# A change to a kernel

A Trainium2 kernel in raw Bass. Each change is traced through the code before it is run; then its result is given, and at the end why.

## The inputs

From the reference program:

~~~python
D_MODEL = 1024
BATCH = 1
SEQ = 256
DEPTH = 2
N_MIXERS = 4
F32 = jnp.float32
ROPE_THETA = 10000.0
DEEPNORM_ALPHA = (2.0 * DEPTH) ** 0.25
DEEPNORM_BETA = (8.0 * DEPTH) ** -0.25
LN_EPS = 1e-5
NEG_INF = -1e30
D_FF = ((8 * D_MODEL + 3 * 256 - 1) // (3 * 256)) * 256
RWKV_HEAD_DIM = 64
RWKV_HEADS = D_MODEL // RWKV_HEAD_DIM
RWKV_LORA_DECAY = 64
RWKV_LORA_ICLR = 64
RWKV_LORA_GATE = 128
RWKV_GN_EPS = 64e-5
GDN_HEAD_DIM = 128
GDN_HEADS = D_MODEL // GDN_HEAD_DIM
GDN_CONV = 4
GDN_CHUNK = 64
GDN_QKV = 3 * GDN_HEADS * GDN_HEAD_DIM
GDN_PROJ = 4 * GDN_HEADS * GDN_HEAD_DIM + 2 * GDN_HEADS
DIFF_HEADS = 8
DIFF_HEAD_DIM = D_MODEL // (2 * DIFF_HEADS)
ATTN_Q_BLOCK = 128
SWA_HEAD_DIM = 64
SWA_Q_HEADS = D_MODEL // SWA_HEAD_DIM
SWA_KV_HEADS = SWA_Q_HEADS // 8
SWA_WINDOW = 128
SWA_QKV = (SWA_Q_HEADS + 2 * SWA_KV_HEADS) * SWA_HEAD_DIM
N_META = 16
BLOCK = 128
SSD_HEADS = 8
SSD_HEAD_DIM = 64
SSD_D = SSD_HEADS * SSD_HEAD_DIM
SSD_GROUPS = 2
SSD_STATE = 64
def setup_inputs(seed=0):
    out = dict(first_inputs(seed))
    for name, value in second_inputs(seed + 1).items():
        if name != "x":
            out[name + "_2"] = value
    return out
def setup_inputs(seed=0):
    import zlib
    import numpy as np
    out = dict(_drawn_inputs(seed))
    spreads = {}
    factors = {'rwkv_w1': 8.0,
     'rwkv_w2': 8.0,
     'rwkv_a0': 5.752,
     'rwkv_k_k': 4.178,
     'rwkv_gn_g': 8.0,
     'rwkv_gn_b': 8.0,
     'gdn_norm_g': 8.0,
     'conv_b_2': 6.205,
     'd_skip_2': 8.0,
     'ssd_norm_g_2': 7.804,
     'fox_f_b_2': 27.984,
     'mla_q_norm_g_2': 8.0,
     'mla_kv_norm_g_2': 8.0}
    for name, (base, spread) in spreads.items():
        noise = np.random.default_rng([zlib.crc32(name.encode()), seed]).standard_normal(out[name].shape)
        drawn = base * np.exp(spread * noise) if base else spread * noise
        out[name] = jnp.asarray(drawn.astype(out[name].dtype))
    for name, factor in factors.items():
        out[name] = (out[name] * factor).astype(out[name].dtype)
    return out
~~~

## The kernel

This version passes the check below. Parts that the changes do not touch are left out, as marked.

~~~python
from contextlib import ExitStack
import numpy as np
import concourse.bass as bass
from concourse import mybir
ALU = mybir.AluOpType
ACT = mybir.ActivationFunctionType
F32 = mybir.dt.float32
F32R = mybir.dt.float32r
AX_X = mybir.AxisListType.X
P = 128
D = 1024
DT = D // P
SEQ = 256
META = 16
TALL = META + SEQ
# ... lines 16 to 18 left out
FT = FF // P
BLOCKS = 16
RING = 5
HIGHS = 3
SLOTS = 10
EPS_LN = 1e-5
# ... lines 25 to 30 stand in the diff
PIECE_SLABS = 4
ADA_SLABS = len(PIECES) * PIECE_SLABS
PROJ_SLABS = 14
def _dense(name, layer, n_tiles, k_tiles):
    return [(name, layer, n, k) for n in range(n_tiles) for k in range(k_tiles)]
def _first_four(tiles, k_tiles):
# ... lines 37 to 90 left out
STAGE_AT = [sum(STAGE_SLABS[x] for x in STAGES[:n]) for n in range(len(STAGES) + 1)]
HIGH_SLOT = {"ffn": 5, "gdn": 7, "mixer": 8}
BETA_AT = [8 * k if k < 4 else 32 + 8 * k for k in range(8)]
def _beta_and_decay(ba):
    full = np.zeros((P, P), np.float32)
    for k, at in enumerate(BETA_AT):
# ... lines 97 to 102 left out
    cols, at = {}, 0
    def add(name, n):
        nonlocal at
        cols[name] = at
        at += n
# ... lines 108 to 133 left out
def constants():
    parts, cols, at = [], {}, 0
    def add(name, a):
        nonlocal at
        a = np.asarray(a, np.float32)
        full = np.zeros((P, a.shape[1]), np.float32)
        full[: a.shape[0]] = a
        cols[name] = at
        at += a.shape[1]
        parts.append(full)
    i = np.arange(P)
    r, c = i[:, None], i[None, :]
    add("ident", r == c)
    add("ones", np.ones((P, P)))
# ... lines 148 to 154 stand in the diff
    add("mean", np.full((P, P), 1.0 / D))
    add("half_mean", np.full((P, P), 2.0 / D))
    add("sign12", np.where(np.arange(12) < 8, 1.0, -1.0)[:, None])
    add("hsel8", np.concatenate([np.repeat(np.arange(8)[None, :] == j, P, 0) for j in range(8)], 1))
    add("reset64", np.broadcast_to((np.arange(SEQ) % 64 != 0)[None, :], (P, SEQ)))
    add("half", np.stack([i < 64, i >= 64], 1))
# ... lines 161 to 165 left out
    add("sel12", np.concatenate([np.repeat(np.arange(12)[:, None] == h, P, 1) for h in range(12)], 1))
    freq = (10000.0 ** (-np.arange(0, 32, 2, dtype=np.float32) / 32)).astype(np.float32)
    ang = (freq[i % 16][:, None] * np.arange(TALL, dtype=np.float32)[None, :]).astype(np.float32)
# ... lines 169 to 178 left out
    add("later64", NEG * (s64 > t64))
    add("less_head_mean", (r == c) - (r // 64 == c // 64) / 64.0)
    cols["_all"] = at
    return cols, np.concatenate(parts, 1)
def stage_tokens(n):
    return SEQ if n < 3 or n == len(STAGES) - 1 else TALL
def after_mixer(l):
    return SEQ if l == DEPTH - 1 else TALL
class Counts:
    def __init__(self):
        self.sent, self.taken, self.last = {}, {}, None
    def sig(self, sem):
        self.sent[sem] = self.sent.get(sem, 0) + 1
        self.last = (sem, self.sent[sem])
        return sem
# ... lines 194 to 196 left out
def first_and_second_block(nc, stream, ada, params, consts, xin, cin, meta, out):
# ... lines 198 to 201 left out
    CC, _ = constants()
    nv, na, ng = nc.vector, nc.scalar, nc.gpsimd
    with ExitStack() as ctx:
# ... lines 205 to 211 left out
        tile_bytes = 4 * TALL
        ctx.enter_context(nc.sbuf_tensor("large", [P, (arena_at - ring_at) // 4 + SLOTS * DT * TALL], F32))
# ... lines 214 to 219 left out
        arena = over("arena", [P, SLOTS, DT, TALL], F32, arena_at)
        arena_parts = over("arena_parts", [P, SLOTS, DT, TALL], F32R, arena_at)
        input_parts = {n: arena_parts[:, slot_] for n, slot_ in (("low", 1), *HIGH_SLOT.items())}
        hidden_parts = {n: over(f"hidden_{n}", [P, FT, TALL], F32R, arena_at + slot_ * DT * tile_bytes)
                        for n, slot_ in (("high", 2), ("low", 6))}
        par = sb("par", [P, PC["_n"]])
        con = sb("con", [P, CC["_n"]])
        cond = sb("cond", [P, DT])
        one = sb("one", [P, 1])
# ... lines 229 to 232 left out
        small = sb("small", [P, 3, TALL])
        silu_t = sb("silu_t", [P, 2, TALL])
        XX = sb("XX", [P, 4, 2, P])
# ... lines 236 to 241 left out
        prob_even = sb("prob_even", [P, 3, TALL])[:, :, :]
        masks = prob_even.rearrange("p a t -> p (a t)")[:, 0:CC["_all"] - CC["_n"]]
        WL = sb("WL", [P, DT, 4])[:, :, :]
        bank = [ctx.enter_context(nc.psum_tensor(f"bank{b}", [P, 512], F32)) for b in range(BANKS)]
# ... lines 246 to 297 left out
        logits_masked, probs_ready, probs_turned = sem("logits_masked"), sem("probabilities_ready"), sem("probabilities_turned")
        value_ready, delta_state = sem("new_values_ready"), sem("delta_state_ready")
        XAS, US = 0, 1
        def x_sums(half, T):
            return acc[:, 0, TALL * half:TALL * half + T]
# ... lines 303 to 306 left out
        def tl(i, j, T=SEQ, t0=0):
# ... lines 308 to 310 left out
        def cm(name, w=P, off=0, rows=P, r0=0):
            return con[r0:rows, CC[name] + off:CC[name] + off + w]
        ident = cm("ident")
        def input_high(stage, k, T):
            return input_parts[stage][:, k, TALL - T:TALL]
        def input_rest(k, T):
            return input_parts["low"][:, k, TALL - T:TALL]
        def input_both(stage, k):
            return arena_parts[:, 1:HIGH_SLOT[stage] + 1:HIGH_SLOT[stage] - 1, k, META:TALL]
# ... lines 320 to 322 left out
            return hidden_parts["high"][:, f, 0:T]
        def hidden_rest(f, T):
            return hidden_parts["low"][:, f, 0:T]
        PK = (0, TALL, TALL + TALL - P)
        flat = lambda s, a, b: arena[:, s].rearrange("p j t -> p (j t)")[:, a:b]
        XD = flat(6, 0, 1536).rearrange("p (n f) -> p n f", n=3)
        FV = flat(5, 4 * TALL, 4 * TALL + 768).rearrange("p (n f) -> p n f", n=3)
        MV = flat(3, 4 * TALL, 4 * TALL + 768).rearrange("p (n f) -> p n f", n=3)
        CB = flat(9, 0, 864).rearrange("p (g f) -> p g f", g=2)
        PKT = XX[:, :, :, :].rearrange("p a b f -> p (a b f)")[:, 0:864].rearrange("p (n f) -> p n f", n=2)
        def prob(h):
            o = 8 * 432 + 3 * TALL * (h % 2)
            return (prob_even, arena[:, 2, 4:7])[h % 4] if h % 4 < 2 else spare[:, o:o + 3 * TALL].rearrange("p (i t) -> p i t", i=3)
        def least(h, i, rows):
# ... lines 337 to 343 stand in the diff
            return masks[:, CC[name] - CC["_n"]:CC[name] - CC["_n"] + w]
        GRAM = flat(3, 0, 2048).rearrange("p (g e c s f) -> p g e c s f", g=2, e=2, c=2, s=2)
        XR = XX.rearrange("p a b f -> p (a b f)").rearrange("p (g e c x f) -> p g e c x f", g=2, e=2, c=2, x=2)
        ZR = ZZ.rearrange("p a f -> p (a f)").rearrange("p (g u f) -> p g u f", g=2, u=4)
        late = con[:, CC["_late"]:CC["_n"]]
        CONDS = silu_t.rearrange("p a t -> p (a t)")[:, 0:32 * DT].rearrange("p (k m) -> p k m", k=DT)
# ... lines 350 to 368 left out
        KEYS = (XX[:, 0:2].rearrange("p n c f -> p n (c f)"), XX[:, 2:4].rearrange("p n c f -> p n (c f)"),
                ZZ.rearrange("p (n c) f -> p n (c f)", n=2), AZ.rearrange("p n c f -> p n (c f)"))
        FIRST_KEYS = XX.rearrange("p n c f -> p n (c f)")
# ... lines 372 to 380 left out
        def xview(T):
            return TALL - T
# ... lines 383 to 385 left out
        def _(sp):
# ... lines 387 to 396 left out
            sp.dma_start(ident, consts[:, 0:P]).then_inc(ident_loaded, 16)
            for a in range(HIGHS):
                ada_slab(a)
            for dst, src in ((par[:, :], params), (arena[:, XAS, :, META:TALL], xin), (arena[:, US, :, 0:META], meta)):
# ... lines 401 to 404 left out
            sp.dma_start(con[:, P:CC["_late"]], consts[:, P:CC["_late"]]).then_inc(consts_loaded, 16)
            sp.dma_start(masks, consts[:, CC["_n"]:CC["_all"]]).then_inc(masks_loaded, 16)
# ... lines 407 to 415 left out
            sp.dma_start(late, consts[:, CC["_late"]:CC["_n"]]).then_inc(late_loaded, 16)
            for s in range(PROJ_SLABS + RING, slabs):
                slab(s)
            for half in range(2):
                js = slice(4 * half, 4 * half + 4)
                sp.wait_ge(output_ready, 4 * half + 4)
                sp.dma_start(out[:, js], arena[:, US, js, META:TALL]).then_inc(stored, 16)
            sp.wait_ge(stored, 32)
        @block.tensor
        def _(eng):
# ... lines 426 to 429 left out
                r = prev[b] or "vector"
                n = pe.nth(free[r][b], 1 if prev[b] else 0)
                prev[b] = None
                return free[r][b], n
            def mm(o, l, r, start=True, stop_=True, hold=False):
                ins = nc.tensor.matmul(o, l, r, start=start, stop=stop_, skip_group_check=True)
                if owed and not hold:
                    ins.then_inc(owed.pop(0), 1)
                return ins
            def transpose_to(o, x, rows=P, hold=False):
                ins = nc.tensor.transpose(o, x, con[0:rows, CC["ident"]:CC["ident"] + rows])
                if owed and not hold:
                    ins.then_inc(owed.pop(0), 1)
                return ins
            def closing(b, reader):
                prev[b] = reader
                return full[reader][b]
            def told(b, reader):
                return full[reader][b]
# ... lines 449 to 451 left out
            def w(key):
# ... lines 453 to 455 left out
                assert M[n] == key, (M[n], key)
# ... lines 457 to 462 left out
            def split_block(key):
# ... lines 464 to 466 left out
                assert M[n] == key, (M[n], key)
# ... lines 468 to 484 left out
            def split_product(o, key, x_high, x_low, first, last, signal=None):
                w_high, w_low = split_block(key)
                by_parts(o, w_high, w_low, x_high, x_low, first, last, signal)
            def first_four(stage, tiles, T, signals):
                for b in range(4):
                    eng.wait_ge(*freed(b))
                for k in range(DT):
# ... lines 492 to 494 left out
                    for b, (w_high, w_low) in enumerate(blocks):
# ... lines 496 to 498 left out
                    for b, (w_high, w_low) in enumerate(blocks):
# ... lines 500 to 529 left out
            def shift(T):
                for b in (1, 2, 3):
                    eng.wait_ge(*freed(b))
                mm(bank[3][:, 0:T], cm("half_mean"), x_sums(0, T), True, True, hold=True).then_inc(told(3, "vector"), 1)
# ... lines 534 to 555 left out
            def norm(T):
# ... lines 557 to 561 left out
                mm(bank[4][:, 0:T], cm("mean"), tl(XAS, 7, T, t0), False, True, hold=True).then_inc(told(4, "vector"), 1)
                eng.wait_ge(squared, pe.nth(squared, 8))
                mm(bank[5][:, 0:T], cm("mean"), tl(9, 7, T), False, True, hold=True).then_inc(told(5, "vector"), 1)
# ... lines 565 to 604 left out
            def row_sums(src_slot, b, reader, sel, width, wait=None):
                eng.wait_ge(*freed(b))
                for j in range(DT):
                    m = mm(bank[b][0:width, 0:SEQ], cm(sel, width, width * j), tl(src_slot, j), j == 0,
                           j == 7, hold=j == 7)
                    if j == 7:
                        m.then_inc(told(b, reader), 1)
# ... lines 612 to 670 left out
            for k in range(8):
# ... lines 672 to 674 left out
                if k == 7:
                    m.then_inc(told(4, "scalar"), 1)
            owed.append(lerp_used)
            eng.wait_ge(lerp_ready, pe.nth(lerp_ready, 8))
            for k in range(8):
                wk = ring[:, ((at[0] - 8 + k) // BLOCKS) % RING, (at[0] - 8 + k) % BLOCKS, :]
                m = mm(bank[5][64:128, 0:SEQ], wk[:, 64:128], L[0](k), k == 0, k == 7, hold=k == 7)
                if k == 7:
                    m.then_inc(told(5, "scalar"), 1)
# ... lines 684 to 749 left out
            def turn_unit(g):
                eng.wait_ge(unit_ready[g], pe.nth(unit_ready[g]))
                for u in range(4):
                    for cc in range(2):
# ... lines 754 to 757 left out
                        if last:
                            m.then_inc(told(g, "scalar"), 1)
            def middle(g, l):
# ... lines 761 to 764 left out
                for u in range(4):
                    for cc in range(2):
# ... lines 767 to 770 left out
                        if last:
                            m.then_inc(told(g, "vector"), 1)
            def merged(g, l):
# ... lines 774 to 777 left out
                for u in range(4):
# ... lines 779 to 782 left out
                    for cc in range(2):
# ... lines 784 to 787 left out
                        if last:
                            m.then_inc(told(b, "vector"), 1)
            def solve_sides(g):
                for tau in range(2):
                    b = FACTOR_BANKS[g][tau]
                    eng.wait_ge(*freed(b))
                    for e in range(2):
                        for cc in range(2):
# ... lines 796 to 799 left out
                            if last:
                                m.then_inc(told(b, "scalar"), 1)
            def solve(g):
                for tau in range(2):
                    b = FACTOR_BANKS[g][tau]
                    eng.wait_ge(sides_ready, pe.nth(sides_ready))
                    for e in range(2):
                        for cc in range(2):
# ... lines 808 to 811 left out
                            if last:
                                m.then_inc(told(b, "scalar"), 1)
# ... lines 814 to 881 left out
            def less_mean(q):
# ... lines 883 to 885 left out
                m.then_inc(told(q, "scalar"), 1)
# ... lines 887 to 912 left out
            for j in range(DT):
# ... lines 914 to 917 left out
                for c in (1, 2, 3):
                    for e in range(2):
# ... lines 920 to 923 left out
                        if last:
                            m.then_inc(told(b, "vector"), 1)
# ... lines 926 to 954 left out
            def gate_rows():
                eng.wait_ge(a2p, pe.nth(a2p))
                for n, (row, c) in enumerate(((0, 0), (0, 1), (4, 0), (4, 1), (5, 0), (5, 1))):
                    m = transpose_to(bank[4][:, 8 * n:8 * n + 8], arena[0:8, 9, row, P * c:P * c + P], rows=8,
                                     hold=n == 5)
                    if n == 5:
                        m.then_inc(told(4, "vector"), 1)
# ... lines 962 to 985 left out
            for p in range(2):
# ... lines 987 to 989 left out
                for hb in range(4):
                    for cc in range(2):
# ... lines 992 to 994 left out
                        if last:
                            m.then_inc(told(4, "scalar"), 1)
                for g in range(2):
                    for u in range(4):
                        h, tau = 4 * p + 2 * g + u // 2, u % 2
                        for cc in range(2):
# ... lines 1001 to 1004 left out
                            if last:
                                m.then_inc(told(2 + g, "vector"), 1)
# ... lines 1007 to 1013 left out
                for hb in range(4):
# ... lines 1015 to 1017 left out
                    if hb % 2:
                        m.then_inc(told(b, "scalar"), 1)
# ... lines 1020 to 1035 left out
                for g in range(2):
                    b = 4 + g
                    for u in range(4):
                        for cc in range(2):
# ... lines 1040 to 1042 left out
                            if last:
                                m.then_inc(told(b, "vector"), 1)
                for g in range(2):
                    for u in range(4):
                        for cc in range(2):
# ... lines 1048 to 1050 left out
                            if last:
                                m.then_inc(told(6 + cc, "scalar"), 1)
                for c in range(4):
                    tau, cc = c // 2, c % 2
                    rows, ts = half_rows(cc), slice(64 * c, 64 * c + 64)
                    if c:
# ... lines 1057 to 1059 left out
                        for hb in range(4):
                            m = mm(bank[0][rows, P * hb:P * hb + P], DKEY[:, cc, hb, tau], DSTATE[:, hb], True, True,
                                   hold=hb == 3)
                            if hb == 3:
                                m.then_inc(told(0, "vector"), 1)
# ... lines 1065 to 1071 left out
                    if c < 3:
                        for hb in range(4):
                            m = mm(bank[2][:, P * hb:P * hb + P], DTOK[rows, 2, hb, tau], DNEW[rows, hb, tau], True, True,
                                   hold=hb == 3)
                            if hb == 3:
                                m.then_inc(told(2, "vector"), 1)
# ... lines 1078 to 1082 left out
                    if p and c in (1, 2):
                        eng.wait_ge(head_squared, pe.nth(head_squared))
                        pair_sums(US, c - 1, 5 + c, META)
            for q in (2, 3):
                eng.wait_ge(head_squared, pe.nth(head_squared))
                pair_sums(US, q, 2 + q, META)
# ... lines 1089 to 1092 left out
            T = TALL
            UA = lambda k: tl(US, k, T)
            QT = ((0, 128), (128, 128), (256, 16))
            def by_packed(o, lhs, rhs, hold):
                for i, (s0, sn) in enumerate(QT):
                    m = mm(o[:, s0:T], lhs(i, sn), rhs[0:sn, PK[i]:PK[i] + T - s0], i == 0, i == 2, hold=hold and i == 2)
                return m
            def mixer(l):
                first_four("mixer", [("mix_in", l, n) for n in range(4)], T, [told(b, "vector") for b in B4])
# ... lines 1102 to 1104 left out
                for k in range(8):
                    c = slice(12 * k, 12 * k + 12)
                    by_parts(bank[4][0:12, 0:T], w_high[:, c], w_low[:, c], input_high("mixer", k, T),
                             input_rest(k, T), k == 0, k == 7, told(4, "scalar"))
# ... lines 1109 to 1115 left out
                for k in range(2):
                    m = mm(bank[4][:, 0:T], cm("ones"), tl(6, k, T), k == 0, k == 1, hold=k)
                    if k:
                        m.then_inc(told(4, "vector"), 1)
                mm(bank[5][:, 0:T], cm("ones"), tl(6, 2, T), True, True, hold=True).then_inc(told(5, "vector"), 1)
# ... lines 1121 to 1128 left out
                for i, (s0, sn) in enumerate(QT):
                    for n, row in enumerate((4, 5)):
                        o = 24 * i + 12 * n
                        m = transpose_to(bank[6][0:sn, o:o + 12], arena[0:12, 9, row, s0:s0 + sn], rows=12,
                                         hold=i == 2 and n)
                        if i == 2 and n:
                            m.then_inc(told(6, "vector"), 1)
                eng.wait_ge(a2p, pe.nth(a2p))
                eng.wait_ge(v2p, pe.nth(v2p))
                for i, (s0, sn) in enumerate(QT):
                    b = (2, 3, 6)[i]
                    eng.wait_ge(*freed(b))
                    for j in range(4):
                        m = transpose_to(bank[b][0:sn, P * j:P * j + P], tl(2, j, T)[:, s0:s0 + sn], hold=j == 3)
                        if j == 3:
                            m.then_inc(closing(b, "vector"), 1)
                for i, (s0, sn) in enumerate(QT):
                    b = (7, 0, 1)[i]
                    eng.wait_ge(*freed(b))
                    for n, (s, j) in enumerate(((4, 2), (4, 3), (5, 2), (5, 3))):
                        m = transpose_to(bank[b][0:sn, P * n:P * n + P], tl(s, j, T)[:, s0:s0 + sn], hold=n == 3)
                        if n == 3:
                            m.then_inc(closing(b, "scalar"), 1)
                for g in range(2):
                    for i, (s0, sn) in enumerate(QT):
# ... lines 1154 to 1156 left out
                        m = mm(bank[b][0:sn, o:o + T - s0], tl(8, 4 + g, T)[:, s0:s0 + sn],
                               tl(2, 5, T)[:, s0:T], True, True, hold=i != 1)
                        if i != 1:
                            m.then_inc(closing(b, "vector"), 1)
                def running_sum(h):
# ... lines 1162 to 1166 left out
                    mm(bank[b][:, 0:T], cm("sel12", P, P * h), arena[:, 9, 5, 0:T], True, True,
                       hold=True).then_inc(told(b, "vector"), 1)
                def state_space(j):
# ... lines 1170 to 1172 left out
                    eng.wait_ge(decayed, pe.nth(decayed))
                    for i, (s0, sn) in enumerate(QT):
                        for e in range(2):
                            h, last = 2 * j + e, i == 2 and e
                            m = mm(bank[b][64 * e:64 * e + 64, s0:T], XD[0:sn, i, 64 * h:64 * h + 64],
                                   EE[0:sn, h, PK[i]:PK[i] + T - s0], i == 0, i == 2, hold=last)
# ... lines 1179 to 1185 stand in the diff
                            h, rows = 2 * p + e, half_rows(e)
                            mm(to(e), tl(7, h, T)[rows, q0:kn], tl(4 if h < 4 else 5, h % 4 // 2, T)[rows, 0:kn], True, False)
                        for e in range(2):
                            h = 2 * p + e
                            if h < 4:
                                m = mm(to(e), cm("sel12", qn, P * (8 + h)), arena[:, 9, 6, 0:kn], False, True, hold=i)
                            else:
                                m = mm(to(e), tl(8, h - 4, T)[:, q0:kn], tl(4, 7, T)[:, 0:kn], False, True, hold=i)
                            if i:
                                m.then_inc(told(2 * e + i // 2, "vector"), 1)
# ... lines 1196 to 1218 stand in the diff
                    running_sum(h)
                for b in range(4):
                    eng.wait_ge(*freed(b))
                logits(0)
                running_sum(4)
# ... lines 1224 to 1236 left out
                for p in range(4):
                    for e in range(2):
                        turned(2 * p + e)
                    if p == 1:
                        eng.wait_ge(a2p, pe.nth(a2p))
                        for g, b in enumerate(SSD_SUM_BANKS):
# ... lines 1243 to 1278 left out
        def _(eng):
# ... lines 1280 to 1303 left out
            def weights_high(q):
# ... lines 1305 to 1308 left out
                act(high[:, q % HIGHS], ring[:, s % RING], ACT.Copy).then_inc(a.sig(high_ready), 1)
            def scaled(a_slab):
                at = a_slab % HIGHS
                eng.wait_ge(ada_loaded[at], 16 * (a_slab // HIGHS + 1))
                for half in range(2):
# ... lines 1314 to 1318 left out
                    act(to, ada_ring[:, at, half], ACT.Copy, scale=cond[:, k:k + 1]).then_inc(a.sig(ada_scaled), 1)
            def piece_rows(n):
# ... lines 1321 to 1323 left out
                act(acc[:, n % 2, 0:512], bank[6][:, :], ACT.Copy).then_inc(a.sig(rows_ready), 1)
# ... lines 1325 to 1341 left out
            def ffn(n, T):
                q0 = STAGE_AT[n]
                weights_high(q0 + 2)
                weights_high(q0 + 3)
                for f in range(FT):
                    eng.wait_ge(gate_full, a.nth(gate_full))
                    two_halves = f >= 2 and T == SEQ
                    if two_halves:
                        act(HALF[:, 0], bank[2 * (f % 3)][:, 0:T], ACT.Copy).then_inc(a.sig(half_out), 1)
# ... lines 1351 to 1355 left out
                    if two_halves:
                        eng.wait_ge(up_full, full_up)
                        act(HALF[:, 1], bank[2 * (f % 3) + 1][:, 0:T], ACT.Copy).then_inc(a.sig(half_out), 1)
# ... lines 1359 to 1382 left out
            act(small[64:128, 0, 0:SEQ], bank[5][64:128, 0:SEQ], ACT.Copy).then_inc(a.sig(a2p), 1)
# ... lines 1384 to 1403 left out
            for n in range(8):
                b = B4[n % 4]
                eng.wait_ge(full_for_scalar[b], a.nth(full_for_scalar[b]))
                act(tl(7, n), bank[b][:, 0:SEQ], ACT.Copy).then_inc(a.sig(free["scalar"][b]), 1)
# ... lines 1408 to 1415 left out
            for n in range(8):
                b = B4[n % 4]
                eng.wait_ge(full_for_scalar[b], a.nth(full_for_scalar[b]))
                act(tl(8, n), bank[b][:, 0:SEQ], ACT.Copy).then_inc(a.sig(free["scalar"][b]), 1)
# ... lines 1420 to 1425 left out
            act(small[0:16, 1, 0:SEQ], bank[5][0:16, 0:SEQ], ACT.Copy).then_inc(a.sig(a2p), 1)
# ... lines 1427 to 1438 left out
            for i in range(DT // 2):
                for g in range(2):
                    for tau in range(2):
                        b = 4 + tau
                        eng.wait_ge(full_for_scalar[b], a.nth(full_for_scalar[b]))
                        act(TOKENS[g][:, tau], bank[b][:, 0:384].rearrange("p (n f) -> p n f", n=3), ACT.Copy).then_inc(a.sig(astep), 1)
                        act(SIDES[g][:, tau, :, 0:64], bank[b][:, 384:512].rearrange("p (n f) -> p n f", n=2), ACT.Copy).then_inc(a.sig(free["scalar"][b]), 1)
                for g in range(2):
                    eng.wait_ge(full_for_scalar[g], a.nth(full_for_scalar[g]))
                    act(XR[:, g, :, :, 0], bank[g][:, 0:256].rearrange("p (e c f) -> p e c f", e=2, c=2), ACT.Copy).then_inc(a.sig(turned_ready[g]), 1)
# ... lines 1449 to 1451 left out
                for g in range(2):
                    for tau in range(2):
                        b = FACTOR_BANKS[g][tau]
                        eng.wait_ge(full_for_scalar[b], a.nth(full_for_scalar[b]))
                        act(SIDES[g][:, tau, :, 64:P], bank[b][:, 0:P].rearrange("p (n f) -> p n f", n=2), ACT.Copy).then_inc(a.sig(sides_ready), 1)
                for g in range(2):
                    for tau in range(2):
                        b = FACTOR_BANKS[g][tau]
                        eng.wait_ge(full_for_scalar[b], a.nth(full_for_scalar[b]))
                        act(SOLVED[g][:, tau], bank[b][:, 0:256].rearrange("p (n f) -> p n f", n=2), ACT.Copy).then_inc(a.sig(solved_ready), 1)
                for g in range(2):
                    for cc in (1, 0):
# ... lines 1464 to 1466 left out
                        act(halves(5), bank[b][:, 0:256].rearrange("p (c q f) -> p c q f", c=2, q=2)[:, :, 1], ACT.Copy).then_inc(a.sig(astep), 1)
                        if cc:
                            act(tl(2, j)[:, 64:P], bank[b][:, 256:320], ACT.Copy).then_inc(a.sig(free["scalar"][b]), 1)
                        else:
                            act(halves(2), bank[b][:, 256:512].rearrange("p (c h f) -> p c h f", c=2, h=2)[:, :, 0], ACT.Copy).then_inc(a.sig(a2v if j == DT - 1 else free["scalar"][b]), 1)
# ... lines 1472 to 1494 left out
            for n in range(24):
# ... lines 1496 to 1503 left out
                act(tl((2, 4, 5)[n // 8], n % 8), XX[:, b].rearrange("p a f -> p (a f)"), ACT.Silu).then_inc(a.sig(conv_taken), 1)
# ... lines 1505 to 1521 left out
            for n in range(24, 32):
                b = n % 4
                eng.wait_ge(full_for_scalar[b], a.nth(full_for_scalar[b]))
                act(tl(6, n - 24), bank[b][:, 0:SEQ], ACT.Copy).then_inc(a.sig(free["scalar"][b]), 1)
# ... lines 1526 to 1535 left out
            for p in range(2):
# ... lines 1537 to 1544 left out
                for g in range(2):
                    eng.wait_ge(full_for_scalar[g], a.nth(full_for_scalar[g]))
                    act(XR[:, g, :, :, 0], bank[g][:, 0:256].rearrange("p (e c f) -> p e c f", e=2, c=2), ACT.Copy).then_inc(a.sig(turned_ready[g]), 1)
                eng.wait_ge(ebeta_ready, 2)
                for hb in range(4):
                    b, h = (4, 6, 7, 5)[hb], 4 * p + hb
                    eng.wait_ge(full_for_scalar[b], a.nth(full_for_scalar[b]))
                    for tau in range(2):
                        by = lambda at: at[:, 8 * tau + h:8 * tau + h + 1]
                        act(DTOK[:, 1, hb, tau], bank[b][:, P * tau:P * tau + P], ACT.Copy, scale=by(ebeta)).then_inc(a.sig(astep), 1)
                        act(DTOK[:, 2, hb, tau], bank[b][:, P * tau:P * tau + P], ACT.Copy, scale=by(cols[:, 32:48])).then_inc(a.sig(astep), 1)
                    for tau in range(2):
                        act(DTOK[:, 0, hb, tau], bank[b][:, 256 + P * tau:256 + P * tau + P], ACT.Copy,
# ... lines 1558 to 1561 left out
                for cc in (0, 1):
                    eng.wait_ge(full_for_scalar[6 + cc], a.nth(full_for_scalar[6 + cc]))
                    act(DKEY[:, cc], bank[6 + cc][:, :].rearrange("p (h c f) -> p h c f", h=4, c=2), ACT.Copy).then_inc(a.sig(key_ready), 1)
                for c in range(4):
                    eng.wait_ge(full_for_scalar[1], a.nth(full_for_scalar[1]))
                    act(arena[:, 7, 4 * p:4 * p + 4, 64 * c:64 * c + 64], bank[1][:, 0:256].rearrange("p (h f) -> p h f", h=4), ACT.Copy).then_inc(a.sig(free["scalar"][1]), 1)
                    evacuated = a.last
                    if p and c in (1, 2):
                        pair_scales(US, c - 1, 5 + c, 1.0 / P, cols[:, 61:62], META)
                eng.wait_ge(*evacuated)
                for q in (2 * p, 2 * p + 1):
                    act(arena[:, US, 2 * q:2 * q + 2, META:TALL], arena[:, 7, 2 * q:2 * q + 2, 0:SEQ], ACT.Square).then_inc(a.sig(head_squared), 1)
            for q in (2, 3):
                pair_scales(US, q, 2 + q, 1.0 / P, cols[:, 61:62], META)
            norm(SEQ, next_highs(2)), norm_out(2, SEQ)
            ffn(2, SEQ)
            act(input_parts["ffn"][:, :, 0:META], arena[:, US, :, 0:META], ACT.Copy).then_inc(a.sig(a2g), 1)
            norm(SEQ, next_highs(3)), norm_out(3, SEQ)
            T = TALL
            QT = ((0, 128), (128, 128), (256, 16))
            def mixer(l):
# ... lines 1583 to 1594 left out
                for n in range(13):
# ... lines 1596 to 1600 left out
                    elif n < 6:
                        for e in range(2):
                            act(tl(7, 2 * (n - 4) + e, T), src, ACT.Copy, scale=cm("half_fox", 1, e)).then_inc(a.sig(free["scalar"][b] if e else astep), 1)
                    elif n < 10:
                        act(tl(4, n - 6, T), src, ACT.Copy).then_inc(a.sig(free["scalar"][b]), 1)
                    else:
                        act(tl(4, n - 6, T), src, ACT.Copy).then_inc(a.sig(free["scalar"][b]), 1)
# ... lines 1608 to 1614 left out
                for n in range(2):
                    eng.wait_ge(full_for_scalar[n], a.nth(full_for_scalar[n]))
                    for e in range(2):
                        act(tl(7, 4 + 2 * n + e, T), bank[n][:, 0:T], ACT.Copy, scale=cm("half_mla", 1, e)).then_inc(a.sig(free["scalar"][n] if e else astep), 1)
                for n in range(4):
                    b = (0, 1, 4, 5)[n]
                    eng.wait_ge(full_for_scalar[b], a.nth(full_for_scalar[b]))
                    act(tl(5, n, T), bank[b][:, 0:T], ACT.Copy).then_inc(a.sig(free["scalar"][b] if n < 3 else a2p), 1)
                for i, (s0, sn) in enumerate(QT):
                    b = (7, 0, 1)[i]
                    eng.wait_ge(full_for_scalar[b], a.nth(full_for_scalar[b]))
                    act(FV[0:sn, i], bank[b][0:sn, 0:256], ACT.Copy).then_inc(a.sig(astep), 1)
                    act(MV[0:sn, i], bank[b][0:sn, 256:512], ACT.Copy).then_inc(a.sig(free["scalar"][b]), 1)
                def decays(j):
# ... lines 1629 to 1635 stand in the diff
                def turned(h):
                    b = 4 + h % 2
                    eng.wait_ge(full_for_scalar[b], a.nth(full_for_scalar[b]))
                    act(PKT[:, h % 2], bank[b][:, 0:432], ACT.Copy).then_inc(a.sig(probs_turned), 1)
                def attended(p):
                    b = ATTENDED_BANKS[p]
                    eng.wait_ge(full_for_scalar[b], a.nth(full_for_scalar[b]))
                    act(tl(US, 4 + p, T), bank[b][:, 0:T], ACT.Copy).then_inc(a.sig(free["scalar"][b]), 1)
                decays(0)
                decays(1)
                exps(0)
                exps(1)
                decays(2)
# ... lines 1649 to 1682 left out
        def _(eng):
# ... lines 1684 to 1781 left out
            def ffn(n, T):
                q0 = STAGE_AT[n]
# ... lines 1784 to 1841 left out
            def lerp_tile(i, s, j):
                nv.scalar_tensor_tensor(out=tl(s, j), in0=tl(9, j), scalar=pc("mu", 8 * i + j),
                                        in1=tl(US, j, SEQ, META), op0=ALU.mult, op1=ALU.add).then_inc(v.sig(lerp_ready), 1)
# ... lines 1845 to 1862 left out
            nv.tensor_scalar(arena[:, XAS, :, 0:META], arena[:, US, :, 0:META], ALPHA, None, ALU.mult).then_inc(v.sig(base_ready), 1)
# ... lines 1864 to 1873 left out
            nv.tensor_tensor(KEY_MEAN, ident, mask64("less_head_mean", P), ALU.subtract).then_inc(v.sig(vstep), 1)
# ... lines 1875 to 1997 left out
            nv.tensor_tensor(HEAD_MEAN, ident, mask64("less_head_mean", P), ALU.subtract).then_inc(v.sig(vstep), 1)
# ... lines 1999 to 2134 left out
            def scaled_pair(q):
                eng.wait_ge(*gated[q])
                eng.wait_ge(head_scaled, v.nth(head_scaled))
                nv.tensor_tensor(two(7, q), two(7, q), arena[:, US, 2 * q:2 * q + 2, META:TALL], ALU.mult).then_inc(v.sig(v2p), 1)
# ... lines 2139 to 2201 left out
            T = TALL
            QT = ((0, 128), (128, 128), (256, 16))
            def mixer(l):
# ... lines 2205 to 2253 left out
                for i, (s0, sn) in enumerate(QT):
                    nv.tensor_copy(TC[0:sn, i, 0:12], bank[6][0:sn, 24 * i:24 * i + 12]).then_inc(v.sig(vstep), 1)
                    nv.tensor_scalar(TC[0:sn, i, 12:24], bank[6][0:sn, 24 * i + 12:24 * i + 24], -1.0, None, ALU.mult).then_inc(v.sig(v2p if i == 2 else vstep), 1)
                eng.wait_ge(*v.last)
                for i, (s0, sn) in enumerate(QT):
                    b = (2, 3, 6)[i]
                    eng.wait_ge(full_for_vector[b], v.nth(full_for_vector[b]))
                    nv.tensor_tensor(XD[0:sn, i].rearrange("p (h f) -> p h f", h=8),
                                          bank[b][0:sn, :].rearrange("p (h f) -> p h f", h=8),
                                          TC[0:sn, i, 0:8].unsqueeze(2).to_broadcast([sn, 8, 64]), ALU.mult).then_inc(v.sig(free["vector"][b]), 1)
                for g in range(2):
                    for i, (s0, sn) in enumerate(QT):
# ... lines 2266 to 2268 left out
                        nv.tensor_tensor(CB[0:sn, g, PK[i]:PK[i] + T - s0], bank[b][0:sn, o:o + T - s0],
                                         cm("until_packed", T - s0, PK[i], sn), ALU.mult).then_inc(v.sig(free["vector"][b] if i != 1 else vstep), 1)
                eng.wait_ge(*v.last)
                def slopes(j):
                    for h in (2 * j, 2 * j + 1):
                        b = (6, 7, 4, 5, 4, 5, 4, 5)[h]
                        eng.wait_ge(full_for_vector[b], v.nth(full_for_vector[b]))
                        for i, (s0, sn) in enumerate(QT):
                            nv.tensor_scalar(EE[0:sn, h, PK[i]:PK[i] + T - s0], bank[b][0:sn, s0:T], decay_col(i, h, sn), 0.0,
                                             ALU.add, ALU.min).then_inc(v.sig(sloped if i == 2 else vstep), 1)
                def weighted(j):
                    eng.wait_ge(decays_ready, v.nth(decays_ready))
                    x = EE[:, 2 * j:2 * j + 2]
                    nv.tensor_tensor(x, x, CB[:, j // 2].unsqueeze(1).to_broadcast([P, 2, 432]), ALU.mult).then_inc(v.sig(decayed), 1)
# ... lines 2283 to 2289 stand in the diff
                        nv.tensor_tensor_reduce(out=prob(h)[0:qn, i, 0:kn], in0=bank[b][0:qn, (0, P, 0)[i]:(0, P, 0)[i] + kn],
                                                in1=cm("hidden_keys", kn, HIDDEN[i], qn), scale=-1.0, scalar=3e38, op0=ALU.add,
                                                op1=ALU.min, accum_out=least(h, i, qn)).then_inc(v.sig(logits_masked), 1)
                def finish(h):
                    eng.wait_ge(a2v, v.nth(a2v, 3))
# ... lines 2295 to 2301 stand in the diff
                eng.wait_ge(*v.last)
                slopes(0)
                slopes(1)
                weighted(0)
                masked(0)
# ... lines 2307 to 2324 left out
                for g, b in enumerate(SSD_SUM_BANKS):
# ... lines 2326 to 2357 left out
        def _(eng):
# ... lines 2359 to 2375 left out
            def stage(n, T, To):
                q0 = STAGE_AT[n]
                weights_low(q0)
                weights_low(q0 + 1)
                eng.wait_ge(input_low, g.nth(input_low, DT))
                weights_low(q0 + 2)
# ... lines 2382 to 2386 left out
                for q in range(q0 + HIGHS, STAGE_AT[n + 1]):
# ... lines 2388 to 2403 left out
            for n in range(len(STAGES)):
                if n == 3:
                    eng.wait_ge(a2g, 1)
                    rest(input_parts["low"][:, :, 0:META], arena[:, US, :, 0:META],
                         input_parts["ffn"][:, :, 0:META].bitcast(F32), meta_low)
                stage(n, stage_tokens(n), stage_tokens(min(n + 1, len(STAGES) - 1)) if STAGES[n] == "mixer" else stage_tokens(n))
def _pack_stream(x):
    def padded(a, rows=P, width=P):
# ... lines 2412 to 2416 left out
    dense = {
        ("rwkv_r", 0): rk[0], ("rwkv_k", 0): rk[1], ("rwkv_v", 0): rk[2],
        ("w1a1", 0): np.concatenate([x["rwkv_w1"][0], x["rwkv_a1"][0]], 1),
        ("w2a2", 0): np.concatenate([x["rwkv_w2"][0], x["rwkv_a2"][0]], 0),
# ... lines 2421 to 2424 left out
    for i in range(DEPTH):
# ... lines 2426 to 2432 left out
        dense["mix_in", i] = np.concatenate([xbc, z, fq, fk, fv, cq, ckv], 1)
# ... lines 2434 to 2447 left out
    for at, (name, layer, n, k) in enumerate(m):
# ... lines 2449 to 2513 left out
~~~

## The check

Each version is built for the chip and then run in the instruction-level simulator with its race detector on. The run must end, and the outputs must be finite and agree with the reference within bounds. A version can fail by a data race, a semaphore race, a deadlock, NaN or inf, wrong values, a read of memory that it has not written, or a refusal by the build. The simulator fills memory that was never written with NaN and refuses most reads of bytes that still belong to an earlier tile. The race detector takes semaphore waits and drains, with what follows from them, as order. Queue order serves between TensorE's matmuls and transposes, except in the row-tile case below; on another engine it does not order a compute instruction's write after an earlier compute instruction's read, whatever the distance. It also counts as data races, when nothing orders them, two engines on one PSUM bank and 32-partition quadrant, reads included; two matmuls from different row tiles of one tiling mode into one bank and quadrant; and two Pool instructions in which different Q7 cores both read or both write the same 16 partitions, the cores being counted from each operand's start partition. A wait on an engine's compute instruction covers its earlier compute instructions. Most reads of SBUF or PSUM bytes last written under another tensor's name are refused, padding included.

## Change 1, to the kernel above

~~~diff
--- before.py
+++ after.py
@@ -25,6 +25,7 @@
 NEG = -1e30
 DECAY_SCALE = float(np.exp(-0.5))
 BANKS = 8
+QUERIES = ((0, META), (META, P), (META + P, P))
 PIECES = [(0, 1), (0, 0)] + [(0, q) for q in range(2, 6)] + [(1, q) for q in range(6)]
 FIRST = 2
 PROJECTION_PIECES = 3
@@ -148,7 +149,7 @@
     at_or_after = np.arange(TALL)[None, :] >= r
     add("until_packed", np.concatenate([at_or_after, at_or_after[:, 0:TALL - P], at_or_after[:, 0:META]], 1))
     key = np.arange(TALL)[None, :]
-    add("hidden_keys", np.concatenate([NEG * (key[:, 0:P] > r), NEG * (key[:, 0:SEQ] > r + P), NEG * (key > r + SEQ)], 1))
+    add("hidden_keys", np.concatenate([NEG * (key[:, 0:q0 + qn] > r + q0) for q0, qn in QUERIES], 1))
     lv = [(r // 2 ** (l + 1) == c // 2 ** (l + 1)) & (r // 2**l % 2 == 1) & (c // 2**l % 2 == 0) for l in range(7)]
     add("hsel", np.concatenate([(np.arange(16)[None, :] == 2 * j + r // 64) for j in range(8)], 1))
     add("hselT", np.concatenate([(np.arange(16)[:, None] == 2 * j + c // 64) for j in range(8)], 1))
@@ -337,7 +338,7 @@
             return cols[0:rows, 4 * (h % 4) + i:4 * (h % 4) + i + 1]
         def total(h, i, rows):
             return cols[0:rows, 16 + 4 * (h % 4) + i:17 + 4 * (h % 4) + i]
-        HIDDEN = (0, P, P + SEQ)
+        HIDDEN = (0, META, META + META + P)
         def decay_col(i, h, sn):
             return TC[0:sn, i, 12 + h:13 + h]
         def mask64(name, w=64):
@@ -1179,7 +1180,7 @@
                             if last:
                                 m.then_inc(closing(b, "vector"), 1)
                 def logits(p):
-                    for i, (q0, qn) in enumerate(QT):
+                    for i, (q0, qn) in enumerate(QUERIES):
                         kn = q0 + qn
                         to = lambda e: bank[2 * e + i // 2][0:qn, (0, P, 0)[i]:(0, P, 0)[i] + kn]
                         for e in range(2):
@@ -1196,23 +1197,23 @@
                 def turned(h):
                     b = 4 + h % 2
                     eng.wait_ge(probs_ready, pe.nth(probs_ready))
-                    for i, (q0, qn) in enumerate(QT):
-                        for kb in range(i + 1):
-                            k0, kn = QT[kb]
-                            o, last = PK[kb] + q0 - k0, (i, kb) == (2, 2)
-                            m = transpose_to(bank[b][0:kn, o:o + qn], prob(h)[0:qn, i, k0:k0 + kn], rows=qn, hold=last)
-                            if last:
-                                m.then_inc(told(b, "scalar"), 1)
+                    for i, k0, kn in ((2, SEQ, META), (1, P, META), (2, P, P), (1, 0, P), (2, 0, P), (0, 0, META)):
+                        (q0, qn), last = QUERIES[i], i == 0
+                        o = PK[k0 // P] + q0 - k0
+                        m = transpose_to(bank[b][0:kn, o:o + qn], prob(h)[0:qn, i, k0:k0 + kn], rows=qn, hold=last)
+                        if last:
+                            m.then_inc(told(b, "scalar"), 1)
                 def attended(p):
                     b = ATTENDED_BANKS[p]
                     vt = FV if p < 2 else MV
                     eng.wait_ge(*freed(b))
                     eng.wait_ge(probs_turned, pe.nth(probs_turned, 2))
-                    for i, (s0, sn) in enumerate(QT):
+                    for i, sn, q0, qn in ((0, META, 0, META), (0, P, META, SEQ), (1, META, P, META), (1, P, META + P, P),
+                                          (2, META, SEQ, META)):
                         for e in range(2):
                             h, last = 2 * p + e, i == 2 and e
-                            m = mm(bank[b][64 * e:64 * e + 64, s0:T], vt[0:sn, i, 64 * (h % 4):64 * (h % 4) + 64],
-                                   PKT[0:sn, e, PK[i]:PK[i] + T - s0], i == 0, i == 2, hold=last)
+                            m = mm(bank[b][64 * e:64 * e + 64, q0:q0 + qn], vt[0:sn, i, 64 * (h % 4):64 * (h % 4) + 64],
+                                   PKT[0:sn, e, PK[i] + q0 - P * i:PK[i] + q0 - P * i + qn], i == 0, i == 2, hold=last)
                             if last:
                                 m.then_inc(closing(b, "scalar"), 1)
                 for h in range(4):
@@ -1629,7 +1630,7 @@
                     eng.wait_ge(sloped, a.nth(sloped, 2))
                     act(EE[:, 2 * j:2 * j + 2], EE[:, 2 * j:2 * j + 2], ACT.Exp).then_inc(a.sig(decays_ready), 1)
                 def exps(h):
-                    for i, (q0, qn) in enumerate(QT):
+                    for i, (q0, qn) in enumerate(QUERIES):
                         x = prob(h)[0:qn, i, 0:q0 + qn]
                         eng.wait_ge(logits_masked, a.nth(logits_masked))
                         act(x, x, ACT.Exp, scale=-1.0, bias=least(h, i, qn), accum_out=total(h, i, qn)).then_inc(a.sig(a2v), 1)
@@ -2283,7 +2284,7 @@
                 def masked(h):
                     if h >= 4:
                         eng.wait_ge(probs_turned, 8 * l + h - 3)
-                    for i, (q0, qn) in enumerate(QT):
+                    for i, (q0, qn) in enumerate(QUERIES):
                         kn, b = q0 + qn, 2 * (h % 2) + i // 2
                         if i != 1:
                             eng.wait_ge(full_for_vector[b], v.nth(full_for_vector[b]))
@@ -2295,7 +2296,7 @@
                     sums = cols[:, 16 + 4 * (h % 4):19 + 4 * (h % 4)]
                     nv.reciprocal(sums, sums).then_inc(v.sig(vstep), 1)
                     eng.wait_ge(*v.last)
-                    for i, (q0, qn) in enumerate(QT):
+                    for i, (q0, qn) in enumerate(QUERIES):
                         x = prob(h)[0:qn, i, 0:q0 + qn]
                         nv.tensor_scalar(x, x, total(h, i, qn), None, ALU.mult).then_inc(v.sig(probs_ready if i == 2 else vstep), 1)
                 nv.memset(EE[:, :, 416:432], 0.0).then_inc(v.sig(vstep), 1)
~~~

### Trace

1. The hunks, in order.
 - `QUERIES` is added: (0,16), (16,128), (144,128).
 - The `hidden_keys` columns are built from it.
 - `HIDDEN`, the offsets into those columns, changes.
 - PE `logits` loops over `QUERIES` (banks 0 to 3).
 - PE `turned` gets a new transpose list (banks 4 and 5).
 - PE `attended` gets five matmul pieces per head instead of three.
 - ScalarE `exps` changes its loop (`prob`, `least`, `total`).
 - VectorE `masked` changes its loop.
 - VectorE `finish` changes its loop. No semaphore is added or removed.

2. Masks. The widths are q0+qn = 16, 144, 272, so the blocks start at 0, 16 and 160. `HIDDEN = (0, META, META + META + P)` gives 0, 16, 160. The total is 432 columns where it was 128+256+272 = 656. The columns of `con` are found by name through `CC`, which `constants()` also uses for the data, so the later offsets move together and space shrinks. Row r of block i hides key > r+q0, which is query q0+r. The masks agree with the new queries.

3. `logits`. For i=0, `to(e)` is bank 2e, rows 0:16, columns 0:16. For i=1 it is bank 2e, rows 0:128, columns 128:272. For i=2 it is bank 2e+1, columns 0:272. All lie under 512 columns. The stationary slices `q0:kn` are 16, 128 and 128 wide, and `cm("sel12", qn, ...)` matches them.
 Can the start flag of i=1 in bank 2e spoil i=0? It clears bits, not data, and both matmuls of i=0 have been issued by then, so the 16 finished columns stay.
 Row tiles 0:64 and 64:128 go to banks {0,1} and {2,3}, so no bank gets both.

4. `logits` signals. `if i:` sends `told(2e)` at i=1 and `told(2e+1)` at i=2. `masked` has `if i != 1: eng.wait_ge(full_for_vector[b], ...)`, so i=0 waits for the signal that i=1 sends on the same bank, and i=2 waits for its own. PE has no further write to bank 2e in this call after that signal, so the vector reads do not meet PE writes.

5. `masked`, `exps` and `finish` counts. Each has three trips as before: three `logits_masked`, three `a2v` against `v.nth(a2v, 3)`, one `probs_ready` at i==2, which is still the last trip. A softmax row is still whole: query q has all keys 0..q in its block, and hidden ones become exp(-1e30) = 0.

6. Which rows of `cols` does `finish` read? `sums = cols[:, 16+4*(h%4):19+4*(h%4)]` takes all 128 partitions. `total(h, 0, 16)` now writes only 16 rows in columns 16, 20, 24, 28; formerly the short column was 18, 22, 26, 30. Are rows 16:128 of the new short columns ever written?
 The writing line is left out. In the delta stage `gate_rows` transposes six sets of 8 columns into `bank[4][:, 0:48]` on all partitions, and `cols[:, 32:48]` then serves as scale for the fifth and sixth set. That points to columns 16:32 being filled by the third and fourth.
 The reciprocal of the stale rows scales no probability, since `total(h, i, qn)` takes 16 rows for i=0. A small doubt remains over stale contents, such as a zero there.

7. `prob` storage. i=2 now covers 128 rows of its third tile, not 16. For h%4 = 1 that is `arena[:, 2, 6]`. Could rows 16:128 hold something live? Rows 0:16 of all 272 columns were already overwritten there, so a full live tile is excluded, and the printed readers of slot 2 in this stage stop at tile 5. `prob_even` and `spare` keep the same three-tile extents. Other uses of these tiles stand in left-out lines.

8. `turned`, with PK = (0, 272, 416) and o = PK[k0//128]+q0-k0.
 - (2,256,16): columns 304:432, rows 0:16.
 - (1,128,16): o = 160, columns 160:288, rows 0:16.
 - (2,128,128): o = 288, columns 288:416, all rows.
 - (1,0,128): 16:144, all rows.
 - (2,0,128): 144:272, all rows.
 - (0,0,16): 0:16, rows 0:16.
 Do the first two spoil other blocks? Columns 304:416 of the first are overwritten by the third, and 160:272 of the second by the fifth. What survives is 416:432 and 272:288, the wanted parts. The Trainium skill states that matmuls start and complete in program order, so the later write wins. All start at row 0, so no different row tile meets. Overwriting rather than adding follows because these banks already hold older data when the passing code transposes into them.

9. `turned` end and copy. `last` is i == 0, the sixth and final entry, so `told(b, "scalar")` follows every write. ScalarE copies `bank[b][:, 0:432]` on 128 rows. Rows 16:128 of columns 0:16, 272:288 and 416:432 are not written now; are they unwritten memory? `running_sum` writes columns 0:272 of banks 4 and 5 on all rows. For 272:288 in bank 4 or 5, the delta stage writes 0:384 and more there in the RWKV loop (`bank[b][:, 0:384]`, b = 4 + tau, is read by ScalarE on all rows). So the bytes have been written under the same bank names. The junk reaches `PKT` only.

10. `attended` operand reads.
 - (0,16,0,16): `PKT[0:16, e, 0:16]`.
 - (0,128,16,256): columns 16:272.
 - (1,16,128,16): rows 0:16, 272:288.
 - (1,128,144,128): 288:416.
 - (2,16,256,16): rows 0:16, 416:432.
 Each is exactly a part that step 8 wrote, so no junk row enters. `FV` and `MV` are still laid out by `QT`: block 1 rows 0:16 are keys 128..143, as needed.

11. `attended` flags. Two pieces have i == 0, so start is given twice per head. The Trainium skill says a first matmul clears the bits of the whole bank in its quadrants. The second start therefore clears bits for columns 0:16. Does a later piece add there? Pieces three to five touch 128:144, 144:272 and 256:272, all inside 16:272, whose bits the second piece set. Columns 0:16 keep their data, and queries 0..15 need no other key block. Heads e use partitions 0:64 and 64:128, different quadrants. The last signal comes at i==2, e==1, after both heads.

12. Reuse of `prob`. `masked` for h>=4 waits `8 * l + h - 3` turned heads; `turned` still gives one increment per head (h=4, l=0: 1, after head 0 was copied). The order stands.

13. Forecast. The sharpest new access is the overlapping transposes of step 8, closed by their order and by the sliced reads of step 10; the double start is closed by disjoint columns. The remaining risk is the stale rows in the reciprocal of step 6. A pass is expected.

Verdict before the run: it passes the check (chance of passing: 90 in 100).

### Result

The version passed the check. It also gave the right result on a Trainium2 chip.

## Why change 1 passed

A near version failed with a data race:

~~~text
PsumBankConflict: PSUM bank conflict (core 0): PE WRITE(bank4) and the earlier PE WRITE(bank4) both use PSUM bank 4, partitions 0-31, and nothing orders them: the earlier instruction is PE instruction #8648 and engine PE is only synchronized with PE instructions through #8635. PSUM collision: two Tensor Engine matmuls from different row tiles (stationary operands at SBUF partitions 0 and 96, tiling mode 32x128) write the same PSUM bank quadrant (partitions 0-15 and 0-15) without ordering. The PE array runs different row tiles of one tiling mode concurrently; on trn2 this is NRT error 1004 (PSUM_COLLISION) at 4 or more fp32 columns per matmul and silently wrong sums at 1-2 columns.
[cut]
~~~

From that version to this one (the hunks that bear on the fault; 3 others are left out):

~~~diff
--- before.py
+++ after.py
@@ -439,6 +438,6 @@
                     ins.then_inc(owed.pop(0), 1)
                 return ins
-            def transpose_to(o, x, rows=P, hold=False, r0=0):
-                ins = nc.tensor.transpose(o, x, con[r0:r0 + rows, CC["ident"] + r0:CC["ident"] + r0 + rows])
+            def transpose_to(o, x, rows=P, hold=False):
+                ins = nc.tensor.transpose(o, x, con[0:rows, CC["ident"]:CC["ident"] + rows])
                 if owed and not hold:
                     ins.then_inc(owed.pop(0), 1)
@@ -1199,8 +1198,8 @@
                     b = 4 + h % 2
                     eng.wait_ge(probs_ready, pe.nth(probs_ready))
-                    for i, k0, kn, r0, rows, o in ((0, 0, META, 0, META, 0), (1, 0, P, 0, P, META), (1, P, META, 96, 32, TALL),
-                                                   (2, 0, P, 0, P, META + P), (2, P, P, 0, P, TALL + 32), (2, SEQ, META, 96, 32, TURNED - 32)):
-                        last = k0 == SEQ
-                        m = transpose_to(bank[b][0:kn, o:o + rows], prob(h)[r0:r0 + rows, i, k0:k0 + kn], rows=rows, hold=last, r0=r0)
+                    for i, k0, kn in ((2, SEQ, META), (1, P, META), (2, P, P), (1, 0, P), (2, 0, P), (0, 0, META)):
+                        (q0, qn), last = QUERIES[i], i == 0
+                        o = PK[k0 // P] + q0 - k0
+                        m = transpose_to(bank[b][0:kn, o:o + qn], prob(h)[0:qn, i, k0:k0 + kn], rows=qn, hold=last)
                         if last:
                             m.then_inc(told(b, "scalar"), 1)
~~~

The easiest place to break is `turned`. One PSUM bank (4 or 5) takes six transposes per head, and nothing waits between them.

The rule comes from the message, the stated check and the Trainium skill on PSUM: queue order serves between TensorE writes, except when different row tiles of one tiling mode write one bank and quadrant.

The near version cut 32-row pieces at `r0` 96 beside `(0, 0, META, 0, META, 0)` at row 0. Its message names stationary partitions 0 and 96, mode 32x128, and output partitions 0-15 for both. Among the six entries, row 0 with `kn` 16 fits only that first one. Its partner is one of the two entries at 96, likely the first of them, `(1, P, META, 96, 32, TALL)`.

Here `prob(h)[0:qn, i, k0:k0 + kn]` and `con[0:rows, ...]` always start at partition 0, with `qn` 128 five times and 16 once. No second row tile exists, so program order holds.

That order is also needed because the full-height blocks overlap. The spilled columns 304:416 and 160:272 are rewritten by later entries, leaving 416:432 and 272:288 as wanted. `attended` reads only `PKT[0:sn, ...]`, so stale rows stay out. Its second start clears bits over 0:16, but later pieces write only inside 128:272.

The trace in hindsight. The forecast was right. Step 8 decided it: the column ranges recount correctly, and "All start at row 0" is the condition the near version broke. Step 13 ranks the overlap first and does not repeat that condition.

Step 9 is false in "the delta stage writes 0:384 and more there in the RWKV loop". The 0:384 read stands in the loop `for i in range(DT // 2)`. The delta loop `for p in range(2)` has its own reads, 0:512 of banks 4 and 5. Either loop covers 272:288, and also 416:432, which the step lists and then leaves uncovered: the first loop reads 384:512 as well.

Steps 6 and 7 rested on left-out lines: the fill of `cols` and other uses of `arena[:, 2, 6]`. The run settles that neither fails the check, and the result was right on a chip.

To carry over. When transposes into one PSUM bank are re-cut, check the start partition and height of each input slice: short slices of one tiling mode starting in different row tiles need ordering when they write one quadrant of it, while slices all starting at partition 0 can rely on program order, even to overwrite each other.
